# A change to a kernel

A Trainium2 kernel in raw Bass. Each change is traced through the code before it is run; then its result is given, and at the end why.

## The inputs

From the reference program:

~~~python
D_MODEL = 1024
BATCH = 1
SEQ = 512
DEPTH = 1
DEC_BATCH = 8
DEC_SEQ = 4
PAST_LEN = 512
PAGE_SIZE = 128
MIX_WIDTH = D_MODEL
HG_HEADS = 4
HG_DIM = (MIX_WIDTH // 2) // HG_HEADS
HG_WIDTH = HG_HEADS * HG_DIM
HG_CHUNK = 32
MB_HEADS = 8
MB_DIM = (MIX_WIDTH - HG_WIDTH) // MB_HEADS
MB_WIDTH = MB_HEADS * MB_DIM
MB_BLOCK = 256
MB_TOPK = 3
MB_QBLK = 64
IN_WIDTHS = (HG_WIDTH, HG_WIDTH, HG_WIDTH, HG_WIDTH, MB_WIDTH, MB_WIDTH, MB_WIDTH)
IN_PROJ = sum(IN_WIDTHS)
MEM_LEN = 256
XA_HEADS = 4
XA_DIM = D_MODEL // XA_HEADS
N_GROUPS = 4
EXP_PER_GROUP = 8
N_EXPERTS = N_GROUPS * EXP_PER_GROUP
EXP_TOPK = 2
D_EXPERT = D_MODEL
MOE_BLK = 128
RMS_EPS = 1e-6
kernel_name = 'hymba_hgrn2_moba_hmoe_step'
~~~

The reference program's inputs, by name, type and shape:

~~~text
x_prompt: float32 [1, 512, 1024]
x_sample: float32 [8, 4, 1024]
state_hgrn: float32 [1, 8, 4, 128, 128]
cache_moba_k: float32 [1, 40, 128, 8, 64]
cache_moba_v: float32 [1, 40, 128, 8, 64]
cache_mem_k: float32 [1, 8, 256, 4, 256]
cache_mem_v: float32 [1, 8, 256, 4, 256]
page_table: int32 [8, 4]
mem_prompt: float32 [1, 256, 1024]
g_mix: float32 [1, 1024]
w_in: float32 [1, 1024, 3584]
hg_lb: float32 [2, 512]
hg_norm: float32 [1, 128]
w_out: float32 [1, 1024, 1024]
g_cross: float32 [1, 1024]
g_mem: float32 [1, 1024]
w_xq: float32 [1, 1024, 1024]
w_xk: float32 [1, 1024, 1024]
w_xv: float32 [1, 1024, 1024]
w_xo: float32 [1, 1024, 1024]
g_ffn: float32 [1, 1024]
w_grp: float32 [1, 1024, 4]
b_grp: float32 [1, 4]
w_exp: float32 [1, 1024, 32]
b_exp: float32 [1, 32]
w1: float32 [1, 32, 1024, 1024]
w3: float32 [1, 32, 1024, 1024]
w2: float32 [1, 32, 1024, 1024]
g_final: float32 [1024]
~~~

## The kernel

This version passes the check below. Parts that the changes do not touch are left out, as marked.

~~~python
from contextlib import ExitStack
import numpy as np
import concourse.bass as bass
from concourse import mybir
F32 = mybir.dt.float32
U32 = mybir.dt.uint32
I32 = mybir.dt.int32
ACT = mybir.ActivationFunctionType
ALU = mybir.AluOpType
AX = mybir.AxisListType.X
P = 128
D = 1024
KC = D // P
SEQ = 512
NT = SEQ // P
NB, NQ = 8, 4
NS = NB * NQ
TOK = SEQ + NS
TILES = [(i, P) for i in range(NT)] + [(NT, NS)]
HG, HD = 4, 128
# ... lines 21 to 28 left out
NE = NG * EPG
# ... lines 30 to 60 left out
    sb = np.full((P, PAST + 2 * NS), NEG)
# ... lines 62 to 86 left out
LAST_HALF = [NT] + list(range(NT))
# ... lines 88 to 98 left out
    def all_of(eng, what, numbers=range(5)):
# ... lines 100 to 147 left out
    def keys_turned(what, b, engines="AVAV"):
# ... lines 149 to 250 left out
    def bank(self, *name):
        return self.psum[BANKS[self.number[name] % RING]]
    def wait_filled(self, eng, *name):
        eng.wait_ge(self.filled, self.number[name] + 1)
    def wait_emptied(self, eng, *name):
        who = self.jobs[self.number[name]][1]
        eng.wait_ge(self.emptied[who], self.rank[name] + 1)
# ... lines 258 to 267 left out
        self.sem, self.n = sem, 0
# ... lines 269 to 274 left out
def step_kernel(nc, a):
    with ExitStack() as ctx:
        def sb(name, shape, dt=F32):
            return ctx.enter_context(nc.sbuf_tensor(name, shape, dt))
        def sem(name):
            return ctx.enter_context(nc.semaphore(name))
        ring = sb("ring", [P, 12, 2, D])
        r_x = sb("r_x", [P, 5 * D])
# ... lines 283 to 296 stand in the diff
        iota = sb("iota", [P, P])
        tokid = sb("tokid", [P, 5])
# ... lines 299 to 307 left out
        hy0 = sb("hy0", [P, 5, HG])
        hnt = nt[:, :, 0:5 * HG].rearrange("p k (i h) -> p k i h", h=HG)
# ... lines 310 to 318 stand in the diff
        gates = sb("gates", [P, 2, 5])
# ... lines 320 to 325 stand in the diff
            v = buf[:, at:at + n]
            if len(shape) == 1:
                return v
            names = "abcd"[:len(shape)]
            kw = {c: s for c, s in zip(names[1:], shape[1:])}
            return v.rearrange(f"p ({' '.join(names)}) -> p {' '.join(names)}", **kw)
        alibi = part(early, 0, 2 * SEQ - P)
        sbias = part(early, 896, PAST + 2 * NS)
# ... lines 334 to 337 left out
        wslot = [part(flat, W0 + 4096 * n, KC, 512) for n in range(2)]
        xr = part(r_x, 0, 5, D)
        hT = part(r_h, 0, KC, TOK)
        mixT = part(r_mix, 0, KC, TOK)
        hn = [part(r_c, D * n, D) for n in range(2)]
        qh = part(r_c, 0, HG, TOK)
        fk = part(r_c, 4 * TOK, HG, TOK)
        mqT = part(r_c, 8 * TOK, 4, TOK)
        mkT = part(r_c, 12 * TOK, 4, TOK)
# ... lines 347 to 358 left out
            hgt[name] = part(flat, at, n)
            at += n
# ... lines 361 to 367 stand in the diff
        osq = part(r_mix, 0, 512)
        s0 = part(r_x, 0, NB, HG, HD)
        vhx = [part(r_c, (12 + n) * TOK, 4, HD) for n in range(2)]
        qx = part(r_mix, 512, HG, NB * NS)
# ... lines 372 to 375 left out
        kbuf = [part(r_h, 0, NPG, 512), part(r_c, 8 * TOK, NPG, 512), part(flat, TAIL + 4096, NPG, 512)]
        vbuf = [part(flat, TAIL, NPG, 512), part(flat, TAIL + 2048, NPG, 512), part(flat, KV + 4096, NPG, 512),
                part(r_h, 4 * TOK, NPG, 512)]
        kT = [part(flat, KV + 2048 * n, 4, PAST) for n in range(2)]
        sx = part(r_c, 0, PAST + NS)
        ptS = part(r_c, TOK, NPG, P)
        ptn = part(r_c, TOK + 512, P)
        osb = part(r_c, TOK + 512 + P, 512)
        qxm = part(flat, TAIL + 7168, 4, NB, 32)
        memx = part(flat, KV + 6144, MT, D)
        memT = part(r_h, 4 * TOK, KC, MEM)
        memk = [part(r_mix, 512, MT, 512), part(flat, KV + 5120, MT, 512)]
        memv = part(r_c, 4 * TOK, MT, D)
# ... lines 389 to 395 stand in the diff
        xvbuf = [part(flat, KV + 2048 * n, MT, D) for n in range(4)]
        xkT = [part(r_h, 2048 * n, KC, MEM) for n in range(2)]
# ... lines 398 to 400 left out
        qxx = part(flat, TAIL + 6144, KC, NB, 32)
# ... lines 402 to 410 left out
        for name, n in (("wr", KC * 40), ("bias", 40), ("lg", 40), ("m8", 8), ("gi", 1), ("ohg", NG), ("pr", NE),
# ... lines 412 to 424 left out
        i8 = sb("i8", [P, 2, 8], U32)
        lg, mt = rt["lg"], rt["mt"].rearrange("p (n k e) -> p n k e", n=5, k=2)
        ms, cs = (rt[name].rearrange("p (n e) -> p n e", n=5) for name in ("ms", "cs"))
# ... lines 428 to 438 stand in the diff
        J = Banks(nc, psum, sem)
        x_in = [sem(f"x{i}_in") for i in range(5)]
        gain0_in, gain_in = sem("gain0_in"), sem("gain_in")
        const_in = sem("const_in")
        ident_in = sem("ident_in")
        w_in = [sem(f"wslot{n}_in") for n in range(2)]
# ... lines 445 to 447 left out
        k_in = [sem(f"k{n}_in") for n in range(3)]
        v_in = sem("v_in")
        xk_in = [sem(f"xk{n}_in") for n in range(3)]
        xv_in = sem("xv_in")
        xr_in = [sem(f"xr{n}_in") for n in range(2)]
        rtw_in = sem("router_weights_in")
        rooted = sem("rooted")
        normed = sem("normed")
# ... lines 456 to 462 left out
        qx_done = sem("qx_done")
        sc_full, sc_free = sem("sample_scores_full"), sem("sample_scores_free")
# ... lines 465 to 470 stand in the diff
        ov_placed, ov_tabled, ov_routed = sem("overflow_placed"), sem("overflow_tabled"), sem("overflow_routed")
        stored_ids = sem("store_indices")
        out_mk, out_mv, out_s, out_memv = (sem(f"out_{n}") for n in ("mk", "mv", "s", "memv"))
        out_memk = [sem(f"out_memk{n}") for n in range(2)]
        out_s0 = [sem(f"out_s0_{n}") for n in range(2)]
        rows_out = [sem(f"rows{n}_out") for n in range(2)]
        zeros_out = sem("zeros_out")
        a_step, v_step, p_step = sem("act_step"), sem("dve_step"), sem("pool_step")
        wm_in = [sem(f"moe_w{r}_in") for r in range(6)]
        wm_odd_in = [sem(f"moe_odd_w{r}_in") for r in range(2)]
        wm_last_in = [sem(f"moe_last_down_w{q}_in") for q in range(2)]
        up_used, down_used = sem("moe_up_weights_used"), sem("moe_down_weights_used")
        xg_in = sem("xg_in")
# ... lines 484 to 488 left out
        rows_in = [sem(f"out_rows{n}_in") for n in range(2)]
        late_in = [sem(f"late_rows{n}_in") for n in range(2)]
        moe_done, late_stored = sem("moe_done"), sem("late_stored")
        yg_in = [sem(f"yg{n}_in") for n in range(5)]
        fin_out = sem("fin_out")
        block = ctx.enter_context(nc.Block())
        CONSTS = [(ident, "c_ident"), (maskd, "c_maskd"), (masko, "c_masko"), (masks, "c_masks"),
# ... lines 496 to 503 left out
        def rows(i):
            return P if i < NT else NS
        def tok(i):
            return slice(P * i, P * i + rows(i))
        last = {"hf": ("hf", 4), "hq": ("hq", 4), "mk": ("mk", 4), "mq": ("mq", 4), "mv": ("mv", 4),
                "hi": ("hi", 4), "hg": ("hg", 4)}
        for n in range(2):
# ... lines 511 to 514 left out
            last[f"xo{n}"] = ("x2", n, (NT, LAST_HALF[-1])[n])
        w_moe = [a["w1"][0], a["w3"][0], a["w2"][0]]
        def moe_place(r, u):
# ... lines 518 to 523 stand in the diff
            return not isinstance(j, int) or 2 * j + c >= 2
        def moe_chunk(r, e):
            m, q = (r % 2, r // 2) if r < 4 else (2, r - 4)
            return w_moe[m][e][512 * q:512 * (q + 1), :].rearrange("(p a) n -> p a n", a=4)
# ... lines 528 to 532 left out
        def _(sp):
            for i in range(NT):
                sp.dma_start(xr[:, i, :], x_rows[:, i, :]).then_inc(x_in[i], 16)
                if i == 0:
                    sp.dma_start(gain[:, :], a["g_mix"].to_broadcast([P, D])).then_inc(gain0_in, 16)
            sp.dma_start(xr[0:NS, NT, :], x_samp).then_inc(x_in[NT], 16)
            def weights(tag):
# ... lines 540 to 544 left out
                if tag == "mk":
                    sp.dma_start(wslot[n % 2][:, 0:KC // 2, :], src[:, 0:KC // 2, :]).then_inc(w_first_in, 16)
                    sp.dma_start(wslot[n % 2][:, KC // 2:, :], src[:, KC // 2:, :]).then_inc(w_in[n % 2], 16)
# ... lines 548 to 570 left out
            sp.wait_ge(out_mv, 32)
# ... lines 572 to 594 left out
            mem_values(range(3, 4))
            J.wait_filled(sp, "XOs", 0, 1)
# ... lines 597 to 612 stand in the diff
                    sp.dma_start(moe_place(r, u), moe_chunk(r, expert)).then_inc(moe_in(r, u), 16)
            def up_weights(b, n, expert):
                for r in range(2, 4):
                    sp.wait_ge(up_used, 4 * b + (4 * n + r - 3))
                    sp.dma_start(moe_place(r, 0), moe_chunk(r, expert)).then_inc(wm_in[r], 16)
            def down_weights(b, n, expert, parts=(4, 5)):
                for place, r in enumerate(parts):
                    if max(parts[:place + 1]) == r:
# ... lines 621 to 632 stand in the diff
            up_weights(0, NE - 1, NE - 1)
            down_weights(0, NE - 2, NE - 2)
# ... lines 635 to 640 stand in the diff
                sp.wait_ge(down_used, 2 * NE)
                with sp.Fori(0, XBLK // 2) as j:
                    with sp.If(2 * j < n_ov):
                        for u in range(2):
                            ex = sp.value_load(ovi[0:1, bass.ds(2 * j + (u + 1), 1)], min_val=0, max_val=NE - 1)
                            first_weights(2 * j, NE + u, u, ex)
                            up_weights(2 * j, NE + u, ex)
                            down_weights(2 * j, NE + u, ex)
            for i, r in TILES:
                sp.wait_ge(normed, 13 + i)
# ... lines 651 to 653 left out
        def _(pool):
# ... lines 655 to 662 left out
            pool.dma_start(ghn[:, :], a["hg_norm"].to_broadcast([P, HD])).then_inc(const_in, 16)
            pool.memset(zeros[:, :], 0.0).then_inc(p_step, 1)
            pool.wait_ge(p_step, 1)
            n = XBLK * CAP * D // P // P
            pool.dma_start(out_rows[NE * CAP:, :].rearrange("(p r) (c d) -> p (r c) d", p=P, d=P),
                           zeros[:, :].unsqueeze(1).to_broadcast([P, n, P])).then_inc(zeros_out, 16)
            pool.wait_ge(normed, 5)
            pool.memset(part(r_x, 0, 2048), 0.0).then_inc(zeroed, 1)
            pool.memset(part(flat, KV + 7 * TOK + 3 * P, 3 * SEQ), 0.0).then_inc(zeroed, 1)
            pool.memset(atts[:, :], 0.0).then_inc(zeroed, 1)
            for k in range(NE // XBLK):
                pool.dma_start(out_rows[XBLK * CAP * k:XBLK * CAP * (k + 1), :].rearrange("(p r) (c d) -> p (r c) d", p=P, d=P),
                               zeros[:, :].unsqueeze(1).to_broadcast([P, n, P])).then_inc(zeros_out, 16)
            pool.dma_start(gain[:, :], a["g_mem"].to_broadcast([P, D])).then_inc(gain_in, 16)
# ... lines 677 to 680 left out
            pool.wait_ge(normed, 7)
            pool.dma_start(gain[:, :], a["g_cross"].to_broadcast([P, D])).then_inc(gain_in, 16)
# ... lines 683 to 686 left out
            for n in range(2):
                pool.wait_ge(out_s0[n], 16)
                pool.dma_start(xr[:, 2 * n:2 * n + 2, :], x_rows[:, 2 * n:2 * n + 2, :]).then_inc(xr_in[n], 16)
            pool.wait_ge(out_s, 16)
            pool.dma_start(xr[0:NS, NT, :], x_samp).then_inc(xr_in[1], 16)
            J.wait_filled(pool, "Os", 1)
            pool.dma_start(wr[:, :, 0:NG], a["w_grp"][0].rearrange("(k p) n -> p k n", p=P)).then_inc(rtw_in, 16)
            pool.dma_start(wr[:, :, 8:40], a["w_exp"][0].rearrange("(k p) n -> p k n", p=P)).then_inc(rtw_in, 16)
            pool.dma_start(rt["bias"][:, 0:NG], a["b_grp"].to_broadcast([P, NG])).then_inc(rtw_in, 16)
            pool.dma_start(rt["bias"][:, 8:40], a["b_exp"].to_broadcast([P, NE])).then_inc(rtw_in, 16)
            pool.dma_start(store, a["c_store"]).then_inc(rtw_in, 16)
            pool.dma_start(gcol[:, 0, :], a["g_ffn"].rearrange("o (k p) -> p (o k)", p=P),
                           allow_slow_non_contiguous=True).then_inc(rtw_in, 16)
            pool.dma_start(gcol[:, 1, :].rearrange("p (q m) -> p q m", q=2),
# ... lines 701 to 709 stand in the diff
                    .then_inc(xk_in[b % 3], 16)
            pool.wait_ge(routed, 1)
            pool.wait_ge(rows_out[0], 48)
            pool.wait_ge(rows_out[1], 32)
            def gather(c):
                if c:
                    pool.wait_ge(xt_full, c)
                pool.indirect_dma_start(xg, None, tok_rows, bass.IndirectOffsetOnAxis(ap=table[:, c:c + 1], axis=0),
                                        bounds_check=TOK - 1, oob_is_err=False).then_inc(xg_in, 16)
            half_rows = out_rows.rearrange("r (h c) -> (r h) c", h=2)
            def store_rows(e):
# ... lines 721 to 724 left out
                pool.indirect_dma_start(half_rows, bass.IndirectOffsetOnAxis(ap=sidx[:, e:e + 1], axis=0), ys[e % 2], None,
                                        bounds_check=2 * NE * CAP - 1, oob_is_err=False).then_inc(rows_in[e % 2], 16)
            gather(0)
            gather(1)
# ... lines 729 to 734 stand in the diff
            for c in range(NE // 2, NBLK // 2):
                with pool.If(n_ov > 2 * c - NE):
# ... lines 737 to 746 left out
        def _(act):
# ... lines 748 to 754 left out
            def norm_root(n, src, junk=None):
                r = src.shape[0]
                rstd_root(n, src, D, hn[n % 2][0:r, :] if junk is None else junk)
            def evac(out, *name, view=None):
                J.wait_filled(act, *name)
                src = J.bank(*name)
                J.empties(act.activation(out, view(src) if view else src, ACT.Copy), *name)
# ... lines 762 to 768 stand in the diff
                    evac(dst, what, i)
                    return
                J.wait_filled(act, what, i)
                for n in range(4):
                    ins = act.activation(dst[0:NS, P * n:P * (n + 1)], J.bank(what, i)[NS * n:NS * (n + 1), 0:P], ACT.Copy)
                J.empties(ins, what, i)
            for i, r in TILES:
                act.wait_ge(x_in[i], 16)
                if i >= 2:
                    J.wait_filled(act, "hT", i - 2, 1)
                norm_root(i, xr[0:r, i, :])
                if i:
                    turned("hT", i - 1)
                if i >= 2:
                    rows_evac(mkn[:, i - 2, :], "mk", i - 2)
            turned("hT", NT)
# ... lines 785 to 788 left out
            act.dma_start(a["mk_sample"][0].rearrange("b t h d -> (b t) (h d)"), mkn[0:NS, NT, :]).then_inc(out_mk, 16)
# ... lines 790 to 850 left out
            act.dma_start(a["mv_prompt"][0, 0].rearrange("(i p) h d -> p i (h d)", p=P), mv).then_inc(out_mv, 16)
            act.dma_start(a["mv_sample"][0].rearrange("b t h d -> (b t) (h d)"), mvs[:, :]).then_inc(out_mv, 16)
# ... lines 853 to 887 left out
            def turn_heads(i):
                evac(mixT[:, 0:HG, tok(i)], "hgT", i,
                     view=lambda s: s[:, 0:HG * rows(i)].rearrange("p (h t) -> p h t", h=HG))
# ... lines 891 to 943 left out
            act.dma_start(a["xv_prompt"][0, 0].rearrange("(i p) h d -> p i (h d)", p=P), memv).then_inc(out_memv, 16)
# ... lines 945 to 1005 left out
            for h in range(XH + 1):
                if h < XH:
                    for i2 in range(2):
# ... lines 1009 to 1014 left out
                            if u == 0:
                                st.did(ins)
# ... lines 1017 to 1023 stand in the diff
                for c in (0, 2):
                    evac(xkT[b % 2][:, 2 * c:2 * c + 2, :], "XKT", b, c, view=lambda s: s.rearrange("p (k t) -> p k t", k=2))
# ... lines 1026 to 1029 left out
            def mem_probs(g):
                if g:
                    J.wait_filled(act, "XOs", g - 1, 1)
                evac(xptS, "XPt", g, view=lambda s: s[:, 0:MT * P].rearrange("p (j n) -> p j n", j=MT))
            def mem_out(g):
                if g:
                    J.wait_filled(act, "XOsT", g - 1, 0)
                evac(xosb[:, 0, :], "XOs", g, 0)
# ... lines 1038 to 1049 left out
            for n, i in enumerate(LAST_HALF):
                x, y, row = xr[0:rows(i), i, :], slice(12 + n, 13 + n), hn[n % 2][0:rows(i), :]
                if n >= 2:
                    act.wait_ge(rows_out[n % 2], 16 * (n // 2))
                J.wait_emptied(act, "x2", 1, i)
# ... lines 1055 to 1062 left out
                act.dma_start(tok_rows[P * i:P * i + rows(i), :], row).then_inc(rows_out[n % 2], 16)
# ... lines 1064 to 1071 left out
            def gate_exp(j, c):
                u = c % 2
                act.wait_ge(up_used, 8 * j + 4 * (c + 1))
                if reused(j, c):
                    act.wait_ge(up_free, 2 * j + (c - 1))
                act.activation(he[u], psum[2 + 2 * u], ACT.Exp, scale=-1.0).then_inc(up_exp, 1)
            def down(j, c, late=False):
                u = c % 2
                act.wait_ge(ht_full, 2 * j + (c + 1))
                act.activation(heT[u].rearrange("p c t -> p (c t)"), psum[6], ACT.Copy).then_inc(ht_free, 1)
                act.wait_ge(down_used, 4 * j + 2 * (c + 1))
                if not late:
                    if reused(j, c):
                        act.wait_ge(rows_in[u], 16 * (j if c >= 0 else j - 1))
                    act.activation(ys[u], psum[7], ACT.Copy).then_inc(y_free, 1)
                    return
                act.wait_ge(rows_in[u], 16 * (NE // 2))
                act.activation(ys[u], psum[7], ACT.Copy).then_inc(y_free, 1)
                act.wait_ge(y_free, 2 * j + (c + 1))
                for half in range(2):
                    act.dma_start(out_rows[bass.ds(2 * CAP * j + CAP * c, CAP), 512 * half:512 * (half + 1)],
                                  ys[u][CAP * half:CAP * (half + 1), :]).then_inc(late_in[u], 16)
# ... lines 1094 to 1131 left out
            act.wait_ge(out_mv, 32)
# ... lines 1133 to 1135 left out
            act.wait_ge(out_memv, 16)
# ... lines 1137 to 1139 left out
        def _(dve):
# ... lines 1141 to 1144 left out
            def evac(out, *name, view=None):
                J.wait_filled(dve, *name)
                src = J.bank(*name)
                J.empties(dve.tensor_copy(out, view(src) if view else src), *name)
# ... lines 1149 to 1153 left out
            def norm_scale(n, src, out):
                r = src.shape[0]
                dve.wait_ge(rooted, n + 1)
                y = refined(y0[0:r, n:n + 1], ss[0:r, n:n + 1], D, [nt[0:r, k, n:n + 1] for k in range(3)], 1)
# ... lines 1158 to 1164 stand in the diff
                norm_scale(i, xr[0:r, i, :], hn[i % 2][0:r, :])
                if i:
                    turned("hT", i - 1)
            turned("hT", NT)
# ... lines 1169 to 1195 left out
            def decayed(h):
# ... lines 1197 to 1226 left out
                if h == 3:
                    dve.wait_ge(gain_in, 16)
# ... lines 1229 to 1461 left out
            dve.wait_ge(gain_in, 32)
# ... lines 1463 to 1483 left out
            for h in range(XH + 1):
# ... lines 1485 to 1490 left out
                if h:
                    for k in range(MT):
                        if h >= 3:
                            J.wait_filled(dve, "XOT", h - 3, 1)
# ... lines 1495 to 1504 left out
            v(dve.memset(part(flat, TAIL + 6144, KC * NB * 32), 0.0))
# ... lines 1506 to 1510 left out
            def mem_keys_turned(b):
                if b >= 2:
                    dve.wait_ge(sc_full, NB // 2 + b // 2)
                for c in (1, 3):
                    evac(xkT[b % 2][:, 2 * c:2 * c + 2, :], "XKT", b, c, view=lambda s: s.rearrange("p (k t) -> p k t", k=2))
# ... lines 1516 to 1521 left out
            def mem_out(g):
                if g:
                    J.wait_filled(dve, "XOsT", g - 1, 1)
                evac(xosb[:, 1, :], "XOs", g, 1)
            def mem_out_turned(g):
                for half in range(2):
                    J.wait_filled(dve, "XOsT", g, half)
# ... lines 1529 to 1535 stand in the diff
            for b in range(4):
                mem_keys_turned(b)
# ... lines 1538 to 1550 left out
            def lists(r, n):
                return iota[0:r, 0:n].unsqueeze(1).to_broadcast([r, 2, n])
            def row_scale(n):
                r = rows(LAST_HALF[n])
# ... lines 1555 to 1557 left out
                v(dve.scalar_tensor_tensor(out=tmp[0], in0=mean, scalar=D * EPS, in1=root, op0=ALU.add, op1=ALU.mult))
                v(dve.scalar_tensor_tensor(out=tmp[1], in0=tmp[0], scalar=-0.5 / D, in1=root, op0=ALU.mult, op1=ALU.mult))
                dve.scalar_tensor_tensor(out=tmp[2], in0=tmp[1], scalar=1.5, in1=root, op0=ALU.add, op1=ALU.mult)\
                    .then_inc(scaled, 1)
            def experts_picked(n):
                i = LAST_HALF[n]
                r = rows(i)
                J.wait_filled(dve, "logit", i)
                dve.wait_ge(scaled, n + 1)
                J.empties(dve.scalar_tensor_tensor(out=lg[0:r, :], in0=J.bank("logit", i)[0:r, 0:40],
                                                   scalar=nt[0:r, 2, 12 + n:13 + n], in1=R["bias"][0:r, :],
                                                   op0=ALU.mult, op1=ALU.add), "logit", i)
                J.wait_emptied(dve, "logit", i)
# ... lines 1571 to 1616 left out
            dve.tensor_tensor(wr, wr, gcol[:, 0, :].unsqueeze(2).to_broadcast([P, KC, 40]), ALU.mult).then_inc(wr_done, 1)
# ... lines 1618 to 1669 left out
            dve.tensor_tensor(R["ohr"].rearrange("p (a n) -> p a n", n=CAP),
                              iota[:, 0:CAP].unsqueeze(1).to_broadcast([P, 10, CAP]),
                              R["rr"].unsqueeze(2).to_broadcast([P, 10, CAP]), ALU.is_equal).then_inc(ov_placed, 1)
# ... lines 1673 to 1690 left out
            def rows_turned(j):
                dve.wait_ge(xt_full, j + 1)
                dve.tensor_tensor(xT[:, 0:4, :], psum[0].rearrange("p (k t) -> p k t", k=4),
                                  gcol[:, 1, 0:4].unsqueeze(2).to_broadcast([P, 4, P]), ALU.mult).then_inc(xt_free, 1)
            def gated_product(j, c):
# ... lines 1696 to 1698 left out
                dve.tensor_scalar(he[u], he[u], 1.0, None, ALU.add).then_inc(dve_moe, 1)
                dve.wait_ge(dve_moe, step + 1)
                dve.reciprocal(he[u], he[u]).then_inc(dve_moe, 1)
                dve.wait_ge(dve_moe, step + 2)
                dve.tensor_tensor(he[u], he[u], psum[2 + 2 * u], ALU.mult).then_inc(dve_moe, 1)
# ... lines 1704 to 1706 left out
                dve.tensor_tensor(h2[u], he[u], psum[3 + 2 * u], ALU.mult).then_inc(up_free, 1)
# ... lines 1708 to 1715 left out
            with dve.Fori(1, NE // 2 - 1) as j:
# ... lines 1717 to 1720 left out
            with dve.If(n_ov > 0):
                with dve.Fori(NE // 2, NBLK // 2) as j:
                    with dve.If(2 * j - NE < n_ov):
                        rows_turned(j)
# ... lines 1725 to 1730 stand in the diff
                x = xr[0:r, i, :]
                v(dve.scalar_tensor_tensor(out=x, in0=yg[i][0][0:r, :], scalar=gates[0:r, 0, i:i + 1], in1=x,
# ... lines 1733 to 1736 left out
            for i, r in TILES:
                if i < NT:
                    expert_rows_added(i + 1)
                norm_scale(17 + i, xr[0:r, i, :], yg[i][0][0:r, :])
        @block.tensor
        def _(pe):
            def turn(what, i, n, ready, rows_src=None):
                r = rows(i)
                pe.wait_ge(normed, ready)
                src = hn[n % 2] if rows_src is None else rows_src
                for half in range(2):
                    J.wait_free(pe, what, i, half)
                    s = J.bank(what, i, half)
# ... lines 1750 to 1752 left out
                    J.fills(ins, what, i, half)
            def weights(tag):
# ... lines 1755 to 1764 stand in the diff
                w = weights(what if not key else f"xq{key[0]}")
                for c in chunks:
                    if c == rows_at:
                        J.wait_free(pe, what, *key, "rows")
                        J.fills(quarters(J.bank(what, *key, "rows"), NT, w, hT), what, *key, "rows")
                    J.wait_free(pe, what, *key, c)
                    s = J.bank(what, *key, c)
                    if c < 4:
                        for k in range(KC):
                            ins = pe.matmul(s, w[:, k, P * c:P * (c + 1)], hT[:, k, 0:SEQ], start=(k == 0), stop=(k == KC - 1))
                    else:
                        J.wait_emptied(pe, what, *key, "rows")
                        ins = pe.transpose(s[:, 0:P], srows[:, :], ident[:, :])
                    J.fills(ins, what, *key, c)
            def rows_of(name, i, w, lhs, inside={}):
                J.wait_free(pe, *name)
                if i == NT:
                    J.fills(quarters(J.bank(*name), i, w, lhs), *name)
                    return
# ... lines 1784 to 1790 stand in the diff
            def weights_inside(h):
                pe.wait_ge(head_ready, h + 1)
                J.wait_free(pe, "attd", h)
                s = J.bank("attd", h)
                for i in range(NT):
                    ins = pe.matmul(s[:, tok(i)], hgt["kd"][:, tok(i)], hgt["qd"][:, tok(i)], start=True, stop=True)
# ... lines 1797 to 1799 left out
                for j in range(3):
                    for i in range(NT):
                        c = slice(P * j + NS * i, P * j + NS * (i + 1))
                        pe.matmul(s[:, c], kb[j][:, tok(i)], hgt["qo"][:, c], start=True, stop=True)
                ins = pe.matmul(s[NS * h:NS * (h + 1), 3 * P:3 * P + NS], hgt["kd"][:, SEQ:TOK], hgt["qd"][:, SEQ:TOK],
# ... lines 1805 to 1808 left out
            def key_rows(i):
                J.wait_emptied(pe, "hT", i, 0)
                J.wait_emptied(pe, "hT", i, 1)
                if i == 0:
                    pe.wait_ge(w_first_in, 16)
                rows_of(("mk", i), i, w, hT)
            for i, r in TILES:
                turn("hT", i, i, i + 1)
# ... lines 1817 to 2093 left out
            for h in range(XH + 1):
# ... lines 2095 to 2102 left out
                if h:
# ... lines 2104 to 2111 left out
                    for c in range(2):
                        J.wait_free(pe, "XOT", g, c)
# ... lines 2114 to 2180 left out
            def stream_turned(n):
                i = LAST_HALF[n]
                r = rows(i)
                J.wait_emptied(pe, "x2", 1, i)
                for half in range(2):
                    J.wait_free(pe, "h3T", i, half)
                    s = J.bank("h3T", i, half)
                    for k in range(4):
                        ins = pe.transpose(s[:, P * k:P * k + r], xr[0:r, i, P * (4 * half + k):P * (4 * half + k + 1)],
                                           ident[0:r, 0:r])
                    J.fills(ins, "h3T", i, half)
            def logit(n):
                i = LAST_HALF[n]
                if n == 0:
                    pe.wait_ge(wr_done, 1)
                J.wait_free(pe, "logit", i)
# ... lines 2197 to 2203 stand in the diff
                J.wait_free(pe, "rank", n)
                pe.wait_ge(picked, n + 1)
# ... lines 2206 to 2215 left out
            def into_table(n):
                r = rows(LAST_HALF[n])
# ... lines 2218 to 2234 left out
            for n, i in enumerate(LAST_HALF):
                rows_of(("x2", 1, i), i, w, oT, {} if n == 0 else {0: lambda: ranked_and_turned(n - 1), 3: lambda: logit(n - 1),
# ... lines 2237 to 2239 left out
            logit(NT)
# ... lines 2241 to 2248 left out
            def rows_turned(j):
                pe.wait_ge(xg_in, 16 * j + 16)
                for k in range(KC):
                    ins = pe.transpose(psum[k // 4][:, P * (k % 4):P * (k % 4 + 1)], every_fourth(xg, k), ident[:, :])
                ins.then_inc(xt_full, 1)
            def up(j, c):
                u = c % 2
                if c == 0:
                    pe.wait_ge(xt_free, 2 * j + 2)
                if reused(j, c):
# ... lines 2259 to 2274 stand in the diff
                u = c % 2
                first = isinstance(j, int) and 2 * j + c == 0
                pe.wait_ge(up_free, 2 * j + (c + 1))
                if not first:
                    pe.wait_ge(ht_free, 2 * j + c)
                for n in range(4):
                    ins = pe.transpose(psum[6][:, P * n:P * (n + 1)], every_fourth(h2[u], n), ident[:, :])
                ins.then_inc(ht_full, 1)
                pe.wait_ge(ht_free, 2 * j + (c + 1))
                if not first:
                    pe.wait_ge(y_free, 2 * j + c)
# ... lines 2286 to 2302 stand in the diff
                up(j, 0)
                down(j, -1)
# ... lines 2305 to 2325 left out
            with pe.Fori(1, NE // 2 - 1) as j:
# ... lines 2327 to 2357 left out
~~~

## The check

Each version is built for the chip and then run in the instruction-level simulator with its race detector on. The run must end, and the outputs must be finite and agree with the reference within bounds. A version can fail by a data race, a semaphore race, a deadlock, NaN or inf, wrong values, a read of memory that it has not written, or a refusal by the build. The simulator fills memory that was never written with NaN and refuses most reads of bytes that still belong to an earlier tile.

## Change 1, to the kernel above

~~~diff
--- before.py
+++ after.py
@@ -283,14 +283,15 @@
         r_h = sb("r_h", [P, KC * TOK])
         r_mix = sb("r_mix", [P, KC * TOK])
         r_c = sb("r_c", [P, 16 * TOK])
-        gain = sb("gain", [P, D])
+        spare = sb("spare", [P, 2 * D])
+        gain = spare[:, 0:D]
         ident = sb("ident", [P, P])
-        maskd = sb("maskd", [P, SEQ])
+        maskd = spare[:, D:D + SEQ]
         early = sb("early", [P, 2400])
         masks = sb("masks", [P, NS])
         bsel = sb("bsel", [P, NB])
         gcol = sb("gcol", [P, 2, KC])
-        mvs = sb("mvs", [NS, 512])
+        mvs = spare[0:NS, D + SEQ:2 * D]
         srows = sb("srows", [P, P])
         before = sb("before", [P, P])
         ones = sb("ones", [P, P])
@@ -310,9 +311,10 @@
         dl = sb("dl", [P, HG, NCH + NB])
         stat = sb("stat", [P, 4, 2 * NT])
         table = sb("table", [P, NBLK // 2], U32)
-        sidx = maskd[:, 0:NE].bitcast(U32)
-        store = maskd[:, NE:3 * NE]
-        stmp = maskd[:, 3 * NE:4 * NE]
+        atts = sb("atts", [P, HG * NS])
+        sidx = atts[:, 0:NE].bitcast(U32)
+        store = atts[:, NE:3 * NE]
+        stmp = atts[:, 3 * NE:4 * NE]
         zeros = sb("zeros", [P, P])
         yidx = sb("yidx", [P, 2, 5], U32)
         ovi = sb("ovi", [1, 1 + XBLK], I32)
@@ -320,6 +322,7 @@
         psum_t = ctx.enter_context(nc.psum_tensor("psum", [P, 8, 512], F32))
         psum = [psum_t[:, n, :] for n in range(8)]
         tok_rows = nc.dram_tensor("tok_rows", [TOK, D], F32, kind="Internal").ap()
+        x2_rows = nc.dram_tensor("x2_rows", [SEQ, D], F32, kind="Internal").ap()
         out_rows = nc.dram_tensor("out_rows", [NBLK * CAP, D], F32, kind="Internal").ap()
         def part(buf, at, *shape):
             n = int(np.prod(shape))
@@ -361,7 +364,6 @@
         assert at <= TAIL
         hgt["kd"] = hgt["bc"]
         kb = [hgt["k1"], hgt["k2"], hgt["k3"]]
-        atts = sb("atts", [P, HG * NS])
         att = part(r_x, 0, HG, SEQ)
         state = part(r_x, 2048, 6, HG, HD)
         kdn = part(r_h, 0, NT, HG, HD)
@@ -389,7 +391,9 @@
         memkT = part(flat, KV + 6144, KC, MEM)
         hnx = [part(r_c, 8 * TOK + D * n, D) for n in range(2)]
         qT = part(r_mix, 0, KC, TOK)
-        oT = part(r_c, 8 * TOK, KC, TOK)
+        oT = part(r_c, 8 * TOK, NT, KC, P)
+        oT_tiles = [part(r_c, 8 * TOK + D * i, KC, P) for i in range(NT)] + [part(r_c, 8 * TOK + NT * D, KC, NS)]
+        h3T = [part(r_h, D * i, KC, P) for i in range(NT)] + [part(r_h, NT * D, KC, NS)]
         xp = [part(r_h, 1024 * n, NT, MEM) for n in range(2)]
         xpt = [part(r_h, 2048 + 1024 * n, MT, SEQ) for n in range(2)]
         xkbuf = [part(flat, TAIL + 2048 * n, MT, D) for n in range(3)]
@@ -428,11 +432,11 @@
         ohr = rt["ohr"].rearrange("p (n k t) -> p n k t", n=5, k=2)
         wr = rt["wr"].rearrange("p (k n) -> p k n", k=KC)
         xg = part(r_c, 0, D)
-        xT = part(r_c, 2048, KC, P)
-        he = [part(r_c, 3072 + 512 * n, 512) for n in range(2)]
-        h2 = [part(r_c, 4096 + 512 * n, 512) for n in range(2)]
-        heT = [part(r_c, 5120 + 512 * n, 4, P) for n in range(2)]
-        ys = [part(r_c, 6144 + 512 * n, 512) for n in range(2)]
+        xT = part(r_c, 1024, KC, P)
+        heT = [part(r_c, 2048 + 512 * n, 4, P) for n in range(2)]
+        ys = [part(r_c, 3072 + 512 * n, 512) for n in range(2)]
+        he = [part(r_c, 8 * TOK + 512 * n, 512) for n in range(2)]
+        h2 = [part(r_c, 8 * TOK + 1024 + 512 * n, 512) for n in range(2)]
         yg = [[part(b, at, D) for b, at in pair] for pair in
               (((r_c, 0), (r_c, D)), ((r_c, 2 * D), (r_c, 3 * D)), ((r_c, 4 * D), (r_c, 5 * D)),
                ((r_c, 6 * D), (r_c, 7 * D)), ((r_h, 0), (r_h, D)))]
@@ -465,6 +469,9 @@
         ss_max, ss_exp, ss_prob = sem("ss_max"), sem("ss_exp"), sem("ss_prob")
         xs_max, xs_exp, xs_prob = sem("xs_max"), sem("xs_exp"), sem("xs_prob")
         xr_new = sem("xr_new")
+        first_in = {n: sem(f"moe_first_w{n}_in") for n in (1, 2, 3, 4)}
+        x2_out = [sem(f"x2_out{i}") for i in range(NT)]
+        x2_back = sem("x2_back")
         r_exp_in, r_exp = sem("router_exp_in"), sem("router_exp")
         scaled, wr_done = sem("row_scales"), sem("router_weights_scaled")
         picked, placed, tabled, routed = sem("picked"), sem("placed"), sem("tabled"), sem("routed")
@@ -518,6 +525,11 @@
             if u == 0 or r >= 2:
                 return ring[:, 2 * r:2 * r + 2, :, :].rearrange("p a b n -> p (a b) n")
             return part(r_mix if r else r_h, 0, 4, D)
+        pairs_of_rows = {2: (part(r_c, 2048, 2, D), part(spare, 0, 2, D)),
+                         3: (part(r_c, 8 * TOK, 2, D), part(r_c, 8 * TOK + 2 * D, 2, D)),
+                         4: (xr[:, 0:2, :], xr[:, 2:4, :])}
+        def first_row(r, kk):
+            return pairs_of_rows[r][kk // 2][:, kk % 2, :]
         def moe_in(r, u):
             return wm_odd_in[r] if u and r < 2 else wm_in[r]
         def reused(j, c):
@@ -597,16 +609,36 @@
             mem_values(range(4, 8))
             J.wait_filled(sp, "XOs", 1, 1)
             for r in range(2, 6):
-                sp.dma_start(moe_place(r, 0), moe_chunk(r, 0)).then_inc(wm_in[r], 16)
+                sp.dma_start(moe_place(r, 0), moe_chunk(r, int(r < 5))).then_inc(wm_in[r], 16)
+            sp.wait_ge(out_mv, 32)
+            for n in range(2):
+                sp.dma_start(pairs_of_rows[2][n], moe_chunk(2, 0)[:, 2 * n:2 * n + 2, :]).then_inc(first_in[2], 16)
             J.wait_filled(sp, "XOsT", 1, 1)
             sp.dma_start(moe_place(1, 1), moe_chunk(1, 1)).then_inc(moe_in(1, 1), 16)
-            for half in range(2):
+            def slot_of(half):
                 J.wait_filled(sp, *last[f"xo{half}"])
                 r = WPOS[f"xo{half}"] % 2
                 sp.dma_start(moe_place(r, 0), moe_chunk(r, 0)).then_inc(wm_in[r], 16)
-            J.wait_filled(sp, "logit", LAST_HALF[-1])
-            sp.wait_ge(xg_in, 16)
-            sp.dma_start(moe_place(0, 1), moe_chunk(0, 1)).then_inc(moe_in(0, 1), 16)
+            def behind_output(i):
+                J.wait_filled(sp, "x2", 1, i)
+                sp.dma_start(first_row(3, i), moe_chunk(3, 0)[:, i, :]).then_inc(first_in[3], 16)
+                J.wait_emptied(sp, "x2", 1, i)
+                sp.dma_start(x2_rows[P * i:P * (i + 1), :], xr[:, i, :]).then_inc(x2_out[i], 16)
+            def behind_logits(i):
+                n = LAST_HALF.index(i)
+                J.wait_filled(sp, "logit", i)
+                sp.dma_start(part(r_h, D * i, D), moe_chunk(0, 1)[:, i, :]).then_inc(first_in[1], 16)
+                sp.wait_ge(rows_out[n % 2], 16 * (n // 2 + 1))
+                sp.wait_ge(x2_out[i], 16)
+                sp.dma_start(first_row(4, i), moe_chunk(4, 0)[:, i, :]).then_inc(first_in[4], 16)
+            slot_of(0)
+            for i in range(NT):
+                if i == NT - 1:
+                    slot_of(1)
+                behind_output(i)
+                if i:
+                    behind_logits(i - 1)
+            behind_logits(NT - 1)
             def first_weights(b, n, u, expert):
                 for r in range(2):
                     sp.wait_ge(up_used, 4 * b + (4 * n + r - 7))
@@ -621,12 +653,14 @@
                         sp.wait_ge(down_used, 2 * b + (2 * n + r - 5))
                     sp.dma_start(moe_place(r, 0), moe_chunk(r, expert)).then_inc(wm_in[r], 16)
             first_weights(0, 2, 0, 2)
-            up_weights(0, 1, 1)
-            with sp.Fori(1, NE - 3, 2) as e:
+            def two_experts(e, first_parts=(4, 5)):
                 for n in range(2):
                     first_weights(e, n + 2, 1 - n, e + (n + 2))
                     up_weights(e, n + 1, e + (n + 1))
-                    down_weights(e, n, e + n, (5, 4) if n else (4, 5))
+                    down_weights(e, n, e + n, (5, 4) if n else first_parts)
+            two_experts(1, (5,))
+            with sp.Fori(3, NE - 3, 2) as e:
+                two_experts(e)
             first_weights(0, NE - 1, 1, NE - 1)
             up_weights(0, NE - 2, NE - 2)
             down_weights(0, NE - 3, NE - 3)
@@ -635,6 +669,8 @@
             for q in range(2):
                 sp.wait_ge(up_used, 4 * (NE - 2) + q + 1)
                 sp.dma_start(moe_place(q, 0), moe_chunk(4 + q, NE - 1)).then_inc(wm_last_in[q], 16)
+            sp.wait_ge(down_used, 1)
+            sp.dma_start(xr[:, 0:NT, :], x2_rows.rearrange("(i p) d -> p i d", p=P)).then_inc(x2_back, 16)
             sp.wait_ge(ov_routed, 1)
             n_ov = sp.value_load(ovi[0:1, 0:1], min_val=0, max_val=XBLK)
             with sp.If(n_ov > 0):
@@ -701,9 +737,6 @@
                            a["g_ffn"].rearrange("o (q p m) -> p (o q) m", q=2, m=4),
                            allow_slow_non_contiguous=True).then_inc(rtw_in, 16)
             for b in range(NB):
-                if b == 3:
-                    pool.wait_ge(normed, 12)
-                    pool.dma_start(gain[:, :], a["g_final"].to_broadcast([P, D])).then_inc(gain_in, 16)
                 if b >= 3:
                     J.wait_filled(pool, "XKT", b - 3, 3)
                 pool.dma_start(xkbuf[b % 3], a["cache_mem_k"][0][b].rearrange("(m p) h d -> p m (h d)", p=P))\
@@ -729,6 +762,9 @@
             for e in range(NE):
                 if e % 2 == 0 and 2 <= e // 2 + 1 < NE // 2:
                     gather(e // 2 + 1)
+                if e == NE - 1:
+                    pool.wait_ge(up_used, 4)
+                    pool.dma_start(gain[:, :], a["g_final"].to_broadcast([P, D])).then_inc(gain_in, 16)
                 store_rows(e)
             pool.wait_ge(ov_routed, 1)
             n_ov = pool.value_load(ovi[0:1, 0:1], min_val=0, max_val=XBLK)
@@ -762,7 +798,7 @@
             def sample_rows(*what):
                 evac(srows[:, :], *what, "rows", view=lambda s: s[:, 0:P])
             def turned(what, i):
-                evac(hT[:, 0:4, tok(i)], what, i, 0,
+                evac(h3T[i][:, 0:4, :] if what == "h3T" else hT[:, 0:4, tok(i)], what, i, 0,
                      view=lambda s: s.rearrange("p (k t) -> p k t", k=4)[:, :, 0:rows(i)])
             def rows_evac(dst, what, i):
                 if i < NT:
@@ -1017,7 +1053,8 @@
                         J.empties(ins, "XS", h, i2)
                 if h:
                     for c in range(2):
-                        evac(oT[:, 2 * (h - 1) + c, 0:SEQ], "XOT", h - 1, c)
+                        evac(oT[:, :, 2 * (h - 1) + c, :], "XOT", h - 1, c,
+                             view=lambda s: s.rearrange("p (i t) -> p i t", i=NT))
             def mem_keys_turned(b):
                 if b >= 2:
                     act.wait_ge(sc_full, NB // 2 + b // 2)
@@ -1158,7 +1195,7 @@
                 dve.scalar_tensor_tensor(out=out, in0=src, scalar=y, in1=gain[0:r, :], op0=ALU.mult, op1=ALU.mult)\
                     .then_inc(normed, 1)
             def turned(what, i):
-                evac(hT[:, 4:8, tok(i)], what, i, 1,
+                evac(h3T[i][:, 4:8, :] if what == "h3T" else hT[:, 4:8, tok(i)], what, i, 1,
                      view=lambda s: s.rearrange("p (k t) -> p k t", k=4)[:, :, 0:rows(i)])
             dve.wait_ge(gain0_in, 16)
             for i, r in TILES:
@@ -1529,7 +1566,7 @@
                     s = J.bank("XOsT", g, half).rearrange("p (c b m) -> p c b m", c=4, b=4)
                     for h in (2 * half, 2 * half + 1):
                         for u in range(2):
-                            ins = dve.tensor_copy(oT[:, 2 * h + u, SEQ + 16 * g:SEQ + 16 * (g + 1)]
+                            ins = dve.tensor_copy(oT_tiles[NT][:, 2 * h + u, 16 * g:16 * (g + 1)]
                                                   .rearrange("p (b t) -> p b t", b=4),
                                                   s[:, 2 * (h % 2) + u, :, NQ * h:NQ * (h + 1)])
                     J.empties(ins, "XOsT", g, half)
@@ -1725,6 +1762,7 @@
                         gated_product(j, 0)
                         gated_product(j, 1)
             dve.wait_ge(gain_in, 48)
+            dve.wait_ge(x2_back, 16)
             def expert_rows_added(i):
                 r = rows(i)
                 dve.wait_ge(yg_in[i], 32)
@@ -1755,10 +1793,12 @@
                 n = WPOS[tag]
                 pe.wait_ge(w_in[n % 2], 16 * (n // 2 + 1))
                 return wslot[n % 2]
+            def rows_at(lhs, i):
+                return oT_tiles[i] if lhs is oT else lhs[:, :, tok(i)]
             def quarters(s, i, w, lhs):
                 for k in range(KC):
                     for n in range(4):
-                        ins = pe.matmul(s[NS * n:NS * (n + 1), 0:P], lhs[:, k, tok(i)], w[:, k, P * n:P * (n + 1)],
+                        ins = pe.matmul(s[NS * n:NS * (n + 1), 0:P], rows_at(lhs, i)[:, k, :], w[:, k, P * n:P * (n + 1)],
                                         start=(k == 0), stop=(k == KC - 1), skip_group_check=True)
                 return ins
             def features_out(what, *key, chunks=range(5), rows_at=0):
@@ -1784,7 +1824,7 @@
                 for k in range(KC):
                     if name == ("mk", 0) and k == KC // 2:
                         weights("mk")
-                    ins = pe.matmul(J.bank(*name), lhs[:, k, tok(i)], w[:, k, :], start=(k == 0), stop=(k == KC - 1))
+                    ins = pe.matmul(J.bank(*name), rows_at(lhs, i)[:, k, :], w[:, k, :], start=(k == 0), stop=(k == KC - 1))
                     if k in inside:
                         inside[k]()
                 J.fills(ins, *name)
@@ -2197,7 +2237,7 @@
                 J.wait_emptied(pe, "h3T", i, 0)
                 J.wait_emptied(pe, "h3T", i, 1)
                 for k in range(KC):
-                    ins = pe.matmul(J.bank("logit", i)[0:rows(i), 0:40], hT[:, k, tok(i)], wr[:, k, :], start=(k == 0), stop=(k == KC - 1))
+                    ins = pe.matmul(J.bank("logit", i)[0:rows(i), 0:40], h3T[i][:, k, :], wr[:, k, :], start=(k == 0), stop=(k == KC - 1))
                 J.fills(ins, "logit", i)
             def ranks(n):
                 r = rows(LAST_HALF[n])
@@ -2259,16 +2299,24 @@
                     pe.wait_ge(up_free, 2 * j + (c - 1))
                 for q in range(2):
                     for m in range(2):
-                        if q == 0:
+                        first = isinstance(j, int) and (j, c, q) == (0, 0, 1)
+                        if first:
+                            pe.wait_ge(first_in[2 + m], (32, 64)[m])
+                        elif isinstance(j, int) and (j, c, q, m) == (0, 1, 0, 0):
+                            pe.wait_ge(first_in[1], 64)
+                        elif q == 0 and (m, c) == (0, 1):
+                            pe.wait_ge(moe_in(0, 1), 16 * j)
+                        elif q == 0:
                             pe.wait_ge(moe_in(m, u), 16 * j + 16)
                         else:
-                            pe.wait_ge(wm_in[2 * q + m], 32 * j + 16 * (c + 1))
+                            pe.wait_ge(wm_in[2 + m], 32 * j + 16 * c)
                         for kk in range(4):
                             k = 4 * q + kk
                             for half in range(2):
                                 ins = pe.matmul(psum[2 + 2 * u + m][CAP * half:CAP * (half + 1), :],
                                                 xT[:, k, CAP * u:CAP * (u + 1)],
-                                                moe_place(2 * q + m, u)[:, kk, 512 * half:512 * (half + 1)],
+                                                (first_row(2 + m, kk) if first else moe_place(2 * q + m, u)[:, kk, :])
+                                                [:, 512 * half:512 * (half + 1)],
                                                 start=(k == 0), stop=(k == KC - 1), skip_group_check=True)
                         ins.then_inc(up_used, 1)
             def down(j, c, last=False, late=False):
@@ -2286,17 +2334,18 @@
                 for q in range(2):
                     if last:
                         pe.wait_ge(wm_last_in[q], 16)
-                    elif late:
-                        pe.wait_ge(wm_in[4 + q], 32 * j + 16 * c)
+                    elif q == 0 and first:
+                        pe.wait_ge(first_in[4], 64)
                     else:
-                        pe.wait_ge(wm_in[4 + q], 32 * j + 16 * (c + 1))
+                        pe.wait_ge(wm_in[4 + q], 32 * j + 16 * (c + q - int(late)))
                     place = moe_place(q, 0) if last else moe_place(4 + q, u)
                     for kk in range(4):
                         k = 4 * q + kk
                         for half in range(2):
                             ins = pe.matmul(psum[7][CAP * half:CAP * (half + 1), :],
                                             heT[u][:, k % 4, CAP * (k // 4):CAP * (k // 4 + 1)],
-                                            place[:, kk, 512 * half:512 * (half + 1)],
+                                            (first_row(4, kk) if first and q == 0 else place[:, kk, :])
+                                            [:, 512 * half:512 * (half + 1)],
                                             start=(k == 0), stop=(k == KC - 1), skip_group_check=True)
                     ins.then_inc(down_used, 1)
             def pair(j):
~~~

### Trace

1. Hunks in order.
 - `spare` [P, 2048] replaces the tensors `gain`, `maskd`, `mvs`.
 - `sidx`, `store`, `stmp` move from `maskd` to `atts`.
 - `x2_rows` is a new DRAM tensor.
 - `oT` becomes tile-major; `oT_tiles` and `h3T` are added (r_c, r_h).
 - `xT`, `heT`, `ys`, `he`, `h2` move inside r_c.
 - New semaphores `first_in`, `x2_out`, `x2_back`.
 - `pairs_of_rows` names places for expert 0's chunks 2, 3, 4.
 - The sync queue's early weight loads, and its peeled loop trip.
 - The reload of `xr` from `x2_rows`.
 - The `g_final` load moves to e = NE-1.
 - Evacuations, `rows_at`, logits, and the MoE waits follow the new layouts.

2. Space and shapes. The old tensors were 1024 + 512 + 512 words per partition; `spare` is 2048. `atts` holds HG*NS = 128 words, exactly 4*NE. There is no growth. `oT` spans r_c 4352 to 8448 and its sample tile 8448 to 8704, the end of r_c. `h3T` spans r_h 0 to 4352, its end. The `XOT` view is [P, 4, 128], and so is `oT[:, :, k, :]`. In `features_out` the parameter `rows_at` shadows the new function only locally; `quarters` still sees the function. Closed.

3. Is a weight count off by one? `moe_chunk(r, int(r < 5))` puts expert 1 first in places 2, 3, 4 and expert 0 first in place 5. Up waits `32 * j + 16 * c`: expert 1 needs 16 and expert 2 needs 32, which match loads 1 and 2. Down waits `32 * j + 16 * (c + q - int(late))`: expert 1 needs 16 on place 4 and 32 on place 5. Both match.

 For the late expert 32, place 4 has had experts 1 to 30, 30 loads, so its load is the 31st and 16*31 is awaited. Place 5 has had 31 loads and 16*32 is awaited. Places 2 and 3 have had experts 1 to 31, and 512 is awaited. `wm_odd_in[0]` starts with expert 3, so j = 1 awaits 16; late expert 33 is load 16 and awaits 256. All close.

4. Does the peeled trip overwrite a place still in use? `two_experts(1, (5,))` loads first halves for experts 3 and 4, up halves 2 and 3, and down part 5 of expert 1, then parts 5 and 4 of expert 2. For expert 1, place 5 waits `down_used` 2*1 + 5 - 5 = 2, after expert 0's second pass. For expert 2, part 5 waits 4, which covers both passes of expert 1, so part 4 needs no other wait. The loop then runs e = 3, 5, ..., 27; a middle trip, e = 15, loads first 17 and 18, up 16 and 17, down 15 and 16. The last trip ends at first 30, up 29, down 28, where the unchanged tail starts with 31, 30, 29. Closed.

5. Chunk 3 of expert 0. `first_row(3, i)` is r_c 4352 + 1024*i, exactly tile i of `oT`. The DMA follows `J.wait_filled(sp, "x2", 1, i)`, when the second output half has read that tile; `slot_of(0)` has already waited for x2 half 0 through its last tile. PE awaits 64 on `first_in[3]`, the total of four DMAs, so no partial count matters. `he` and `h2` overwrite the region, but `gate_exp(0, 0)` waits `up_used` 4, after all four passes. Closed.

6. Chunk 0 of expert 1 in r_h. `behind_logits(i)` writes r_h 1024*i, the place of `h3T[i]`, after `logit` i is filled. The sample tile starts at 4096 and is not hit. PE awaits `first_in[1]` 64. The tile-major layout is what makes each row free on its own. Closed.

7. Chunk 4 in `xr`. `behind_output(i)` waits until x2 half 1 is emptied and copies xr row i to `x2_rows`. `first_row(4, i)` overwrites that row after `x2_out[i]` 16, after `rows_out`, and after the logits. For i = 0 to 3, n = 1 to 4: `rows_out[1]` 16, `rows_out[0]` 32, `rows_out[1]` 32, `rows_out[0]` 48. These follow the Scalar engine's row DMAs. PE's `stream_turned` precedes the logits. The way back waits `down_used` 1, after the four rows of q = 0 were read; DVE waits `x2_back` 16 before the sum. The sample row is not touched. Closed.

8. `gain` and the mask half of `spare`. Sync writes them after `XOs` (1, 1), behind the cross normalization that read `gain`; the printed normalization feeds the transposes that lead to the queries. `mvs` is read by the DMA that increments `out_mv`, and `sp.wait_ge(out_mv, 32)` covers both DMAs on that semaphore. `g_final` returns after `up_used` 4, when chunk 2's rows have been read, and DVE's `gain_in` 48 counts three loads. Closed. Apart from Pool's memset, the uses of `atts` before `store` is loaded are left out; the load keeps its wait on `Os` 1.

9. The other half of chunk 2: `part(r_c, 2048, 2, D)`, words 2048 to 4096. Who else has those words? `memv = part(r_c, 4 * TOK, MT, D)` is 2176 to 4224, so 1920 words overlap. Its readers are PE's prompt cross attention and a DMA, `act.dma_start(a["xv_prompt"]..., memv).then_inc(out_memv, 16)`. The PE reads come earlier in PE's in-order stream than `XOs` 1, 1, so that side is ordered.

10. Is the DMA's read of `memv` finished before the sync write? The write is preceded by `J.wait_filled(sp, "XOs", 1, 1)` and `sp.wait_ge(out_mv, 32)`. The first is a matmul completion and says nothing about a store issued by the Scalar engine. The second is a different semaphore: it counts the `mv_prompt` and `mv_sample` stores, issued before the `xv_prompt` store. Sync already has `sp.wait_ge(out_mv, 32)` earlier in its stream, so the new wait adds no ordering at all.

 The only printed wait on `out_memv` is `act.wait_ge(out_memv, 16)`, at the end of the Scalar stream. The Trainium skill (DMA: Bandwidth & Descriptors) states that completion is not FIFO per issuing engine and that the ordering available is a DMA's own completion semaphore, so earlier stores on that queue prove nothing about this one.

11. Could some other chain carry it? The row stores, counted by `rows_out`, are issued later by the Scalar engine, and sync waits for them only in `behind_logits`, after this write. Before the change, the first printed writers in these words were `xT` and `he`, both behind `routed` and `rows_out`; now sync writes much earlier. Sync lines 572 to 594 are left out, so a wait on `out_memv` there cannot be excluded, but no printed line holds one. The finding: a DMA write into r_c 2176 to 4096 and a DMA read of `memv` that no printed line orders.

12. Remaining places. `xT` at r_c 1024 lies on `hn[1]`; DVE writes it after `xt_full`, which follows `xg_in`, which follows pool's waits on `rows_out` 48 and 32. `heT` and `ys` lie on `first_row(2, 0)` and `first_row(2, 1)`, read before `up_used` 4 and written after expert 0's product. No cycle appears in sync's new waits: x2, logits and row stores need none of the new loads. Closed.

13. Weighing. Counts, shapes and deadlock close. The one open access is the early load of chunk 2 over `memv`, guarded by `out_mv` where the overlapped buffer's store counts on `out_memv`. The store was issued long before, so the data would probably be intact, but a race detector looks at order and not luck. Forecast: a data race between the `first_in[2]` load and the `xv_prompt` store, with the left-out sync lines as the remaining doubt.

Verdict before the run: it fails with a data race (chance of passing: 27 in 100).

### Result

The version failed with a data race.

~~~text
RaceCondition: Single-core race (core 0)
WRITE(r_c) without proper synchronization with prior op READ(r_c) that updates out_memv to 16, but this WRITE only waited on out_memv >= 0. Both are SDMA packets (numbered per (queue, engine) ring, over the whole run, in the order their producers registered them): prior is packets on HWDGE queue of Activation (qActDynamicHW) engines 0,1,2,3,4,5,6,7,8,9,10,11,12,13,14,15 (#7 on engine 0); current is packets on HWDGE queue of SP (qSPDynamicHW) engines 0,1,2,3,4,5,6,7,8,9,10,11,12,13,14,15 (#100 on engine 0): different DMA queues, and nothing but a waited semaphore orders packets across queues. R [cut]
Prior Instruction I-1908 : ACT DMACopy wait:S[dve_emptied]>=79 out=[dt.float32@xv_prompt_set:[[1024, 128], [131072, 2], [1, 1024]]] in=[dt.float32@r_c_set+2176:[[8704, 128], [1024, 2], [1, 1024]]] queue=qActDynamicHW mode=Copy oob_is_err=True cce_op=AluOpType.bypass single_packet=False ant_dge_precooked=True  update:S[out_memv]+=16
Current Instruction I-728 :  SP DMACopy wait:S[out_mv]>=32 out=[dt.float32@r_c_set+2048:[[8704, 128], [1, 2048]]] in=[dt.float32@w1_set+524288:[[4096, 128], [1, 2048]]] queue=qSPDynamicHW mode=Copy oob_is_err=True cce_op=AluOpType.bypass single_packet=False ant_dge_precooked=True  update:S[moe_first_w2_in]+=16
~~~

## Trying a fix

Steps 9 to 11 found this fault: the `first_in[2]` load I-728 writes r_c 2048 to 4096, the `xv_prompt` store I-1908 reads `memv` from 2176, and sync waited on `out_mv` 32 alone. The repair supplies `out_memv` 16; the message's tail is cut.

~~~diff
--- before.py
+++ after.py
@@ -612,4 +612,5 @@
                 sp.dma_start(moe_place(r, 0), moe_chunk(r, int(r < 5))).then_inc(wm_in[r], 16)
             sp.wait_ge(out_mv, 32)
+            sp.wait_ge(out_memv, 16)
             for n in range(2):
                 sp.dma_start(pairs_of_rows[2][n], moe_chunk(2, 0)[:, 2 * n:2 * n + 2, :]).then_inc(first_in[2], 16)
~~~

The store's full increment of 16 arrives only when its read of `memv` is over, so the load is ordered behind it. The wait on `out_mv` stays for the `mvs` part of `spare`. The store needs none of the later expert weights, so no cycle of waits appears. The count of 16 matches the one printed store. The remaining risk is a second race among the moved buffers, likely only through a left-out line; passing is expected. Chance of passing: 86 in 100.

The patched version passed the check.

The run confirms that the wait on `out_memv` closes the reported race and that no other fault shows in the simulator; the patched version was not run on a chip. The patch cures the fault and keeps the whole change, though this load can no longer start before the store ends. "`out_mv` 32 alone" leaves out `J.wait_filled(sp, "XOs", 1, 1)`. The `out_mv` wait kept for `mvs` repeats an earlier one on sync.

## Why change 1 failed

The deciding rule is in the message and in the Trainium skill (DMA: Bandwidth & Descriptors): only a waited completion semaphore orders DMAs on different queues. Before the change, the first printed writers of these words, `xT` and `he`, came behind pool's `rows_out` waits. Those row stores follow the `xv_prompt` store on the Scalar queue, which likely supplied the order. A chip could be harmed too, since weights may overwrite `memv` before the store reads it; not run.

The trace in hindsight. The trace's forecast of a data race was right. Steps 9 to 11 decided it and hold: the 1920-word overlap, the wait on `out_mv` where the store counts on `out_memv`, and the absence of another chain.

The result settles step 11's doubt about left-out sync lines: no wait on `out_memv` came before the load. The patched version adds only that wait, so its run showed no fault in the remaining layouts and counts that it exercised; step 3's late counts are used only where `n_ov` is above 0.

Step 9's claim that PE's reads of `memv` come earlier rested on left-out lines. So did step 8's on the cross normalization, and step 8 did not examine the readers of `maskd`. Step 13's "probably be intact" was a guess.

To carry over. When a DMA load is moved earlier into reused SBUF, list every earlier access to those words and check that the load waits on something ordered after it. For a store's read, that is the store's own completion semaphore or one that provably follows the read, not one with a similar name that counts earlier stores.
